# Transformer block with attention, gated recurrence and a gated feed-forward network

A Trainium2 kernel in Tile, and a series of changes to it. Each change is traced through the code, then its result is given.

The kernel projects a normalized input into four gated-recurrence heads and eight attention heads, joins their outputs in an output projection with residual and layer norm, and runs a gated feed-forward network whose large products are cut into seven block products. In the projections and the feed-forward products each float32 operand is split into a hi and a lo part, and each product is three matmuls (hi·hi, hi·lo, lo·hi) accumulated in PSUM. ScalarE and VectorE evacuate PSUM and, together with GpSimd, split operands and normalize, while DMAs from the sync and gpsimd queues load weights and pass intermediates through DRAM scratch such as `vdr`, `mixd`, `a1d` and `hd_`. Generators such as `qk_proj`, `early_out` and `first_parts` interleave later work with the current phase. Tile orders accesses by the dependencies it records, and tiles of one tag share slots in the order of their first writes.

## The inputs

The reference program's inputs, by name, type and shape:

~~~text
x: float32 [1, 1024, 1024]
ln_emb_g: float32 [1024]
ln_emb_b: float32 [1024]
w_in: float32 [1, 1024, 3592]
fox_f_bias: float32 [1, 8]
fox_norm_g: float32 [1, 512]
hgrn_lower_bounds: float32 [1, 512]
hgrn_norm_g: float32 [1, 512]
w_o: float32 [1, 1024, 1024]
ln_mix_g: float32 [1, 1024]
ln_mix_b: float32 [1, 1024]
w_up: float32 [1, 1024, 5632]
conv_w: float32 [1, 3, 5632]
conv_b: float32 [1, 5632]
w_down: float32 [1, 2816, 1024]
ln_ffn_g: float32 [1, 1024]
ln_ffn_b: float32 [1, 1024]
~~~

## The kernel

This version passes the check below. Parts that the changes do not touch are left out, as marked.

~~~python
import math
from contextlib import ExitStack
import numpy as np
import concourse.bass as bass
import concourse.tile as tile
from concourse import mybir
F32 = mybir.dt.float32
F32R = mybir.dt.float32r
BF16 = mybir.dt.bfloat16
U8 = mybir.dt.uint8
AF = mybir.ActivationFunctionType
ALU = mybir.AluOpType
AX = mybir.AxisListType
PSUM = bass.MemoryType.PSUM
P = 128
S = 1024
D = 1024
NT = S // P
KT = D // P
AW = 512
RW = 512
NAH = 8
NRH = 4
FF = 2816
NFF = FF // P
CH = 128
NCH = S // CH
KH = KT // 2
ALPHA = 2.0 ** 0.25
LN_EPS = 1e-5
RMS_EPS = 1e-6
NEG = -1.0e30
FCLIP = -41.5
GROUPS = [2] * 9 + [4]
NF = 6
NF3 = 8
LEVELS = [32, 64, 16, 8, 1, 4, 2]
LATE = 7
PADD = range(0, 14)
NSTF = 7
UPO = 1
LNT = ""
LNX = ('M', 'PS', 'P', 'P')
LNXP = (2, 3)
XG = 4
WOC = 1
WCA = 1
VIL = 2
VTB = (1, 0)
RV3 = 0
NFM4 = (5, 6, 5, 7)
EO = 1
SM1 = 0
POP = 0
PCUT = ((0, 512), (512, 1024), (0, 0), (0, 0))
HLE = 1
NFM = (6, 5, 4, 6)
RB = 1
RV = 1
RQH = 'p'
RQL = 'p'
PT0 = 8
PH = 1
XH = 1
XO = 8
XK = 8
LNO = ''
LNF = 'PM'
FPR = -60
TCUT = (0, 512, 768, 1024)
TOUT = (0, 256, 512, 768, 1024)
W1 = 4
NSTT = 8
PW = range(0, 20)
NH = 1
NL = 3
VPT = 0
XT = 1
LAG = 2
WOP = range(1, 8, 2)
WIP = (2, 4, 6)
FILLP = 0
FILLH = 60
KDTE = 'scalar'
LVE = "scalar"
ULE = 'scalar'
M0 = (3, 2, 1, 0)
EARLY = ('eq', 'eb0', 'eg', 'ea0')
PRT = ('eb1', 'ek')
FIRST = 12
DHE = 'vector'
DLE = 'pool'
KORD = [4, 5, 6, 7, 0, 1, 2, 3]
JOBS = [(7, KORD[:6]), (6, KORD[:6]), (5, KORD[:6]), (4, KORD[:6]), (7, KORD[6:]), (6, KORD[6:]), (5, KORD[6:]), (4, KORD[6:])]
MASKED = [16, 8, 4, 2, 1]
L2E = 0
MW = (len(MASKED) + 2) * 64
PP_FOX, PP_HG, PP_LB, PP_CB, PP_CW = 0, 4, 8, 12, 12 + 2 * NFF
PP_N = PP_CW + 3 * 2 * NFF
C_ID, C_ONE, C_BD, C_TRI, C_OH, C_RST = 0, 128, 256, 384, 512, 513
C_N = C_RST + S
class Groups:
    def __init__(self, pool, tag, order):
        self.t = {j: pool.tile([P, XG, S], F32R, name=tag, tag=f"{tag}{n}") for n, j in enumerate(order)}
    def __getitem__(self, key):
        p, k, c = key
        if isinstance(k, slice):
            return self.t[k.start // XG][p, k.start % XG:k.start % XG + k.stop - k.start, c]
        return self.t[k // XG][p, k % XG, c]
def body(tc, x, rows, fbias, pp, wi, wt, wo, wup, wdn, cst, msk, out):
# ... lines 111 to 116 left out
    def f(ap):
        return ap.bitcast(F32)
    top = ExitStack()
    with top:
        pool = lambda es, name, bufs=1, side="left", **kw: es.enter_context(
            tc.tile_pool(name=name, bufs=bufs, side=side, reuse_waits="tile", **kw))
# ... lines 123 to 134 left out
        def bigt():
            return big.tile([P, S], F32, name="pb", tag="pb")
        def smt(n):
            return small.tile([P, 512], F32, name=f"ps{n}", tag=f"ps{n}")
        def cyc():
            nsm[0] += 1
            return smt(nsm[0] % 4)
        ct = cp.tile([P, C_RST], F32, name="ct")
# ... lines 143 to 145 left out
        rst = cp.tile([P, S], F32, name="rst", tag="rst")
        ppt = cp.tile([P, PP_N], F32, name="ppt")
        mt = cp.tile([P, MW], U8, name="mt")
        idb = cp.tile([P, P], BF16, name="idb")
        trib = cp.tile([P, P], BF16, name="trib")
        half = cp.tile([P, 2], F32, name="half")
# ... lines 152 to 155 left out
        crow = cp.tile([P, S], F32R, name="crow", tag="crow")
        def late_consts():
# ... lines 158 to 160 left out
            mraw = wp.tile([P, S], F32, name="wraw", tag="wraw")
# ... lines 162 to 170 left out
        def split(hi, lo, src):
            nc.scalar.copy(hi, src)
            tt(lo, src, f(hi), ALU.subtract)
        def load_w(src, th="whi", tl="wlo"):
            raw = wp.tile([P, KT, P], F32, name="wraw", tag="wraw")
            nc.sync.dma_start(raw, src.rearrange("p (k c) -> p k c", k=KT))
            hi = wp.tile([P, KT, P], F32R, name="whi", tag=th)
            lo = (cp if tl == "rst" else wp).tile([P, KT, P], F32R, name="wlo", tag=tl)
# ... lines 179 to 184 left out
            return hi, lo
        def proj(src, ps, ah, al):
            hi, lo = load_w(src)
            for k in range(KT):
# ... lines 189 to 193 left out
                yield
        def proj_by_halves(src, ps, ah, al):
            w = load_w(src)
            for h in range(2):
                yield from proj_half(w, ps[:, h * 512:(h + 1) * 512], ah, al, h)
        last_mm = [None]
        def proj_half(w, ps, ah, al, h):
            hi, lo = w
            for k in range(KT):
                for n, (l, r) in enumerate(((hi, ah), (hi, al), (lo, ah))):
                    last_mm[0] = mm(ps, lhsT=l[:, k, :], rhs=r[:, k, h * 512:(h + 1) * 512],
                                    start=k == 0 and n == 0, stop=k == KT - 1 and n == 2)
                yield
        def ln_stats(pl, src, mode=""):
            st = pl.tile([P, 12], F32, name="lnst", tag="lnst", bufs=2)
            nc.vector.bn_stats(st[:, 0:6], src[:, 0:512])
            nc.vector.bn_stats(st[:, 6:12], src[:, 512:1024])
            mv = pl.tile([P, 4], F32, name="lnmv", tag="lnmv", bufs=2)
            nc.vector.bn_aggr(mv[:, 0:2], st)
            ln_rstd(mv, "P" in mode)
            return mv
        def ln_rstd(mv, pe):
            (nc.gpsimd.tensor_scalar if pe else ts)(mv[:, 1:2], mv[:, 1:2], LN_EPS, None, ALU.add)
            nc.gpsimd.tensor_tensor(mv[:, 2:3], mv[:, 1:2], mhalf, ALU.pow)
        def ln_shift(mv, minus):
            if minus:
                act(mv[:, 3:4], mv[:, 0:1], AF.Copy, scale=-1.0)
            else:
                stt(mv[:, 3:4], mv[:, 0:1], -1.0, mv[:, 2:3], ALU.mult, ALU.mult)
        def ln_scale(mv, y, x, g, minus):
            if minus:
                act(y, x, AF.Identity, bias=mv[:, 3:4])
                stt(y, y, mv[:, 2:3], g, ALU.mult, ALU.mult)
            else:
                act(y, x, AF.Identity, bias=mv[:, 3:4], scale=mv[:, 2:3])
                tt(y, y, g, ALU.mult)
        def layer_norm(pl, src, dst, g, b, add=tt, mode=None):
            mode = LNO if mode is None else mode
            mv = ln_stats(pl, src, mode)
            if "S" in mode:
                stt(dst, src, mv[:, 0:1], g, ALU.subtract, ALU.mult)
                stt(dst, dst, mv[:, 2:3], b, ALU.mult, ALU.add)
                return
            ln_shift(mv, "M" in mode)
            ln_scale(mv, dst, src, g, "M" in mode)
            add(dst, dst, b, ALU.add)
        def bcast_row(pl, r, name, tag=None):
            t = pl.tile([P, D], F32, name=name, tag=tag or name)
            nc.sync.dma_start(t, rows[r:r + 1, :].broadcast_to([P, D]))
            return t
# ... lines 244 to 255 left out
        ir = irp.tile([P, NT, RW], F32, name="ir")
        fa = irp.tile([P, NT, NAH], F32, name="fa")
        with ExitStack() as es:
# ... lines 259 to 262 left out
            def load_x(i):
                xin[i] = p2.tile([P, D], F32, name=f"xin{i}", tag="xin", bufs=3)
                nc.sync.dma_start(xin[i], x[i * P:(i + 1) * P, :])
            if XH:
                xin[0] = p2.tile([P, D], F32, name="xin0", tag="xin", bufs=3)
# ... lines 268 to 272 left out
            wih = p0.tile([P, KT, 520], F32R, name="wih")
            wil = p0.tile([P, KT, 520], F32R, name="wil")
            raws = []
            def load_wi(ks):
                for k in ks:
                    raw = wr.tile([P, 520], F32, name="wir", tag="wir")
                    nc.sync.dma_start(raw, wi[k])
                    raws.append(raw)
            if XH:
                g0, b0 = (p0.tile([P, D], F32, name=f"gb0{r}") for r in range(2))
# ... lines 283 to 292 left out
            def split_wi(ks):
                for k in ks:
                    nc.scalar.copy(wih[:, k, :], raws[k])
                    e_ = nc.gpsimd.tensor_tensor if k in WIP else tt
                    e_(wil[:, k, :], raws[k], f(wih[:, k, :]), ALU.subtract)
# ... lines 298 to 339 left out
        def cpq(e):
            return {"s": nc.scalar.copy, "v": nc.vector.tensor_copy, "p": nc.gpsimd.tensor_copy}[e]
        def subq(e):
            return nc.gpsimd.tensor_tensor if e == "p" else tt
        def qk_proj(p, o, getps, rawt=None):
            for nm, src, sca in (("q", wt[p], 0.125), ("k", wt[4 + p], 1.0)):
                w = load_w(src)
                hi = qkp.tile([P, S], F32R, name=nm + "h", tag=nm + "h")
                lo = qkp.tile([P, S], F32R, name=nm + "l", tag=nm + "l")
                for h in range(2):
                    hs = slice(h * 512, (h + 1) * 512)
                    ps = getps(h)
                    yield from proj_half(w, ps, xhi, xlo, h)
                    if rawt:
                        raw = rawt(h)
                        act(raw, ps, AF.Copy, scale=sca)
                        cpq(RQH)(hi[:, hs], raw)
                        subq(RQL)(lo[:, hs], raw, f(hi[:, hs]), ALU.subtract)
                    else:
                        act(hi[:, hs], ps, AF.Copy, scale=sca)
                        stt(lo[:, hs], ps, sca, f(hi[:, hs]), ALU.mult, ALU.subtract)
                o[nm + "h"], o[nm + "l"] = hi, lo
        qk = [dict() for _ in range(4)]
        def v_proj(p, getps, vtile, vstage, getpt, rawt=None):
            w = load_w(wt[20 + p])
            vt = vtile()
            def pj(h):
                ps = getps(h)
                yield from proj_half(w, ps, xhi, xlo, h)
                nc.scalar.copy(vt[:, h * 512:(h + 1) * 512], ps)
# ... lines 370 to 372 left out
            for h in range(2):
# ... lines 374 to 379 left out
                vs = vstage(h)
                vv = vs.rearrange("p (t n e) -> p t n e", t=4, n=2)
                pv = pt.rearrange("p (t n e) -> p t n e", t=4, n=2)
                if rawt and (RV3 if p == 3 else RV):
                    raw = rawt(h)
                    nc.scalar.copy(raw, pt)
                    pv = raw.rearrange("p (t n e) -> p t n e", t=4, n=2)
                    cpq(RQH)(vv[:, :, :, 0:64], pv)
                    subq(RQL)(vv[:, :, :, 64:128], pv, f(vv[:, :, :, 0:64]), ALU.subtract)
# ... lines 389 to 391 left out
                if p == 0:
                    nc.gpsimd.dma_start(vdr[h], f(vs))
                vres[p].append(vv)
                yield
        vres = [[] for _ in range(4)]
        def chain(*gens):
            for g in gens:
                yield from g
        gv = pool(qkp_es, "gv")
        ep_es = ExitStack()
        ep = pool(ep_es, "ep")
        def et(tag, dt=F32):
            return (gv if tag[0] == "g" else ep).tile([P, S], dt, name=tag, tag=tag)
        with ExitStack() as es:
# ... lines 406 to 408 left out
            lb = sm.tile([P, 6, NRH], F32, name="lb", bufs=1)
# ... lines 410 to 416 left out
            LBV = lb[:, 1]
# ... lines 418 to 423 left out
            fb = sm.tile([P, NAH], F32, name="fb")
            nc.sync.dma_start(fb, fbias.broadcast_to([P, NAH]))
            fbb = fb.rearrange("p (o h) -> p o h", o=1).broadcast_to([P, NT, NAH])
            zg = sm.tile([P, NT, NAH], F32, name="zg")
# ... lines 428 to 432 left out
            clin = sh.tile([P, S], F32, name="clin", tag="s")
# ... lines 434 to 439 left out
            con = sh.tile([P, S], F32, name="con", tag="s")
            nc.vector.memset(con[0:NAH], 1.0)
            cc = sh.tile([P, S], F32, name="cc", tag="s")
# ... lines 443 to 447 left out
            zr = sh.tile([P, S], F32, name="zr", tag="s")
# ... lines 449 to 454 left out
            def S_(name):
                return sh.tile([P, S], F32, name=name, tag="s")
# ... lines 457 to 490 left out
            def halves():
                return [cyc() for _ in range(2)]
            lvc = nc.scalar.copy if LVE == "scalar" else nc.vector.tensor_copy
            onesr = sm.tile([P, P], F32R, name="onesr", bufs=1)
            nc.scalar.copy(onesr, ones)
            def dsplit(hi, lo, src):
                (nc.scalar.copy if DHE == "scalar" else nc.vector.tensor_copy)(hi, src)
                (nc.gpsimd.tensor_tensor if DLE == "pool" else tt)(lo, src, f(hi), ALU.subtract)
            def colsum(ps, hi, lo):
                mm(ps, lhsT=onesr, rhs=hi, start=True, stop=False)
                mm(ps, lhsT=onesr, rhs=lo, start=False, stop=True)
            def hgrn(h):
                o = hd[h]
                k, b, q, gs, a = o["k"], o["b"], o["q"], o["g"], o["a"]
                V = lambda c: ir[:, c, h * P:(h + 1) * P]
                SC = et("g1").rearrange("p (c t) -> p c t", c=NCH)
                ph = sh.tile([P, S], F32R, name="dph", tag="s")
                pl = sh.tile([P, S], F32R, name="dpl", tag="s")
# ... lines 509 to 517 left out
                for lv in LEVELS:
# ... lines 519 to 539 left out
                    if lv == 2 and L2E:
# ... lines 541 to 545 left out
                        ph2 = sh.tile([P, S], F32R, name="dph", tag="s")
                        pl2 = sh.tile([P, S], F32R, name="dpl", tag="s")
# ... lines 548 to 558 left out
                    if lv == 1:
                        pp_ = sh.tile([P, 2, 512], F32R, name="dp1", tag="s")
# ... lines 561 to 606 left out
                el = sm.tile([P, NCH], F32, name="el", tag="el")
# ... lines 608 to 654 left out
                mh = sh.tile([P, S], F32R, name="mh", tag="s")
                ml = sh.tile([P, S], F32R, name="ml", tag="s")
# ... lines 657 to 660 left out
            def pjq(h):
                t = bigt()
                return t[:, 0:512]
# ... lines 664 to 666 left out
            for h in range(NRH):
                gp = hgrn_proj(h + 1) if h + 1 < NRH else chain(
                    qk_proj(0, qk[0], pjq),
                    v_proj(0, pjq, lambda: S_("vt"),
                           lambda h: sh.tile([P, S], F32R, name="vst", tag="s"),
                           (lambda h: cyc()) if VPT else lambda h: vpt.__next__()))
                for _ in hgrn(h):
                    for _ in range(NH if h + 1 < NRH else NL):
                        c0 = tc.cur_priority
                        tc.cur_priority = c0 + FILLH
                        next(gp, None)
                        tc.cur_priority = c0
                for _ in gp:
# ... lines 680 to 682 left out
        wol = Groups(xp, "xlo", range(KT // XG - 1, -1, -1))
        m3 = {}
        gb1 = []
        xrs = {}
        mxs = {}
        late = set()
        raws_wo = {}
        def fetch_wo(ki):
            raw = wp.tile([P, D], F32, name="wraw", tag="wlo" if ki in (2, 3) else "wraw")
            nc.sync.dma_start(raw, wo[KORD[ki]])
            raws_wo[ki] = raw
        def load_wo(ki):
            k = KORD[ki]
            raw = raws_wo.pop(ki)
            for c in range(WOC):
                cs = slice(c * D // WOC, (c + 1) * D // WOC)
                nc.scalar.copy(woh[:, k, cs], raw[:, cs])
                (nc.gpsimd.tensor_tensor if ki in WOP else tt)(wol[:, k, cs], raw[:, cs], f(woh[:, k, cs]), ALU.subtract)
            if ki + 4 < KT:
                fetch_wo(ki + 4)
        def load_rec(i, first=False):
            c = slice(i * P, (i + 1) * P)
            pl, tg = (cp, "rst") if first else (qkp, ("qh", "kh")[i % 2])
            mr = pl.tile([P, 2, 4, P], F32R, name="mr", tag=tg)
# ... lines 707 to 712 left out
        def load_att(i, n=3):
            c = slice(i * P, (i + 1) * P)
            if i == 7:
                ma = m3["ma"].tile([P, 2, 3, P], F32R, name="ma", tag="asq")
            else:
                ma = qkp.tile([P, 2, 3, P], F32R, name="ma", tag=("ql", "kl")[i % 2])
            for j in range(2):
                nc.sync.dma_start(f(ma[:, j, 0:n]), mixd[j, 0:n, :, c].rearrange("k p c -> p k c"))
            mxs[i, 1] = ma
        def load_late(i):
            c = slice(i * P, (i + 1) * P)
            if "late" not in m3:
                m3["late"] = m3["vp"].tile([P, 4, 2, P], F32R, name="m2", tag="vhl")
            nc.sync.dma_start(f(m3["late"][:, i % 4]), mixd[:, 2, :, c].rearrange("j p c -> p j c"))
            late.add(i)
        def lhs(i, j, k):
            if k >= 4:
                return mxs[i, 0][:, j, k - 4, :]
            if k == 2 and i in late:
                return m3["late"][:, i % 4, j]
            if k < 3:
                return mxs[i, 1][:, j, k, :]
            return m3["hl"][j][:, i * P:(i + 1) * P]
        def o_step(ps, i, h, k, first, last):
            hs = slice(h * 512, (h + 1) * 512)
            for n, (j, r) in enumerate(((0, woh), (0, wol), (1, woh))):
                mm(ps, lhsT=lhs(i, j, k), rhs=r[:, k, hs], start=first and n == 0, stop=last and n == 2)
        with ExitStack() as es:
# ... lines 741 to 745 left out
            def raw_half(h):
                if h == 0:
                    rq.append(cp.tile([P, S], F32, name="rq", tag="rst"))
                return rq[-1][:, h * 512:(h + 1) * 512]
# ... lines 750 to 753 left out
            for n in ("k21", "q11", "k11"):
                stk[1][n[0:2]] = sp.tile([P, S], F32R, name=n)
            us[0] = sp.tile([P, S], F32, name="u", tag="u")
            oht = cp.tile([P, S], F32R, name="oht", tag="crow")
            act(oht, rst, AF.Identity, scale=0.0, bias=ct[:, C_OH:C_OH + 1])
            def head_load(hd_):
# ... lines 760 to 777 left out
                if hd_ == 0:
                    vres[0].clear()
                    for hf in range(2):
                        vs = a2.tile([P, S], F32R, name="vst", tag="vhl")
                        nc.gpsimd.dma_start(f(vs), vdr[hf])
                        vres[0].append(vs.rearrange("p (t n e) -> p t n e", t=4, n=2))
            def scores(hd_, m):
                d = stk[hd_ % 2]
                prb = []
                for t in range(2):
                    i = 2 * m + t
                    n = (i + 1) * P
                    if m < SM1:
                        both = bigt() if t == 0 else both
                        ps = both[:, t * 512:(t + 1) * 512]
                    else:
                        ps = bigt()
                    qs = slice(i * P, (i + 1) * P)
                    for st_i, (qn, kn) in enumerate((("q1", "k1"), ("q2", "k2"))):
                        for h in range(0, n, 512):
                            w = min(512, max(256, n - h))
                            mm(ps[:, h:h + w], lhsT=d[qn][:, qs], rhs=d[kn][:, h:h + w],
                               start=st_i == 0, stop=st_i == 1 and h + 512 < n)
                    pe = mm(ps[:, i * P:n], lhsT=idb, rhs=trib, start=False, stop=True)
                    hook.append(pe.ins)
                    sml = cp.tile([P, 4], F32, name="sml", tag="sml", bufs=4)
                    nc.vector.tensor_reduce(sml[:, 0:1], ps[:, 0:n], AX.X, ALU.max, negate=True)
                    pr = et(PRT[t]) if m % 2 else a2.tile([P, 768], F32, name="pr", tag="pr")
                    act(pr[:, 0:n], ps[:, 0:n], AF.Exp, bias=sml[:, 0:1], accum_out=sml[:, 1:2])
                    prb.append((pr, sml, n))
                return prb
            def normalize(prb):
                for pr, sml, n in prb:
                    nc.vector.reciprocal(sml[:, 2:3], sml[:, 1:2])
                    ts(pr[:, 0:n], pr[:, 0:n], sml[:, 2:3], None, ALU.mult)
            def weighted(hd_, m, prb, u, fill):
# ... lines 814 to 817 left out
                for kb in range(0, nk, 2):
                    hi = a1.tile([P, 2, 2 * P], F32R, name="pth", tag=f"pth{kb}")
                    lo = a1.tile([P, 2, 2 * P], F32R, name="ptl", tag=f"ptl{kb}")
# ... lines 821 to 851 left out
                ul = a2.tile([64, 2 * P], F32, name="ul", tag="ul", bufs=1)
# ... lines 853 to 868 left out
            def pair_out(p, m, u):
                if p not in mhs:
                    mhs[p] = gv.tile([P, S], F32R, name="amh", tag="g0")
# ... lines 872 to 879 left out
            def pair3_out(m, u):
                if "hl" not in m3:
                    m3["hl"] = [wp.tile([P, S], F32R, name=f"m3{j}", tag="wlo") for j in range(2)]
                sq = a1.tile([P, S], F32, name="asq", tag="asq")
                rms_out(3, u, sq[:, 0:2 * P], *m3["hl"], m * 2 * P, (m + 1) * 2 * P)
            def jt():
                return smt(3)
            m3["vp"] = a2
            m3["ma"] = a1
            def pre_out():
                for ki in range(4):
                    fetch_wo(ki)
                xrs[7] = wp.tile([P, D], F32, name="xr", tag="whi")
                load_rec(7, True)
            def early_out():
# ... lines 895 to 897 left out
                for i, ks in JOBS:
                    while (2 not in done and 2 in ks) or (i < 7 and 7 not in loaded):
                        yield
                    new = (i, 1) not in mxs
                    if new:
                        if i < 7:
                            xrs[i] = wp.tile([P, D], F32, name="xr", tag="whi" if (i % 2 if XT else i > 5) else "wraw")
# ... lines 905 to 909 left out
                    if 3 in ks and not gb1:
                        gb1.append(bcast_row(gv, 2, "g1r", "g0"))
                        gb1.append(bcast_row(cp, 3, "b1r", "crow"))
                    for h in range(2):
                        hs = slice(h * 512, (h + 1) * 512)
                        ps = jt()
                        for ki, k in enumerate(ks):
                            if i == 7 and h == 0 and new:
                                load_wo(ki + 1)
                            while k == 3 and (3, i // 2) not in done:
                                yield
                            o_step(ps, i, h, k, ki == 0, k == ks[-1])
                            yield
                        if new:
# ... lines 924 to 934 left out
            def cpy(e):
                return nc.scalar.copy if e == "scalar" else nc.vector.tensor_copy
# ... lines 937 to 947 left out
            def mark(h):
                qready.add(h)
                yield from ()
# ... lines 951 to 954 left out
            for n in range(len(steps) + 1):
                cur = nxt
                nxt = None
                if n < len(steps):
                    h, m = steps[n]
                    if m == 3 and h % 2 == 0:
# ... lines 961 to 964 left out
                        if h < 6:
                            gp = chain(qk_proj(h // 2 + 1, qk[h // 2 + 1], lambda _: jt(), rawt),
                                       mark(h + 2),
                                       v_proj(h // 2 + 1, lambda _: jt(),
                                              lambda: a1.tile([P, S], F32, name="vt", tag="asq"),
                                              (lambda h: a2.tile([P, S], F32R, name="vst", tag="vhl")) if h == 2 else
                                              (lambda h: gv.tile([P, S], F32R, name="vst", tag=("g1", "g2")[h])), lambda h: smt(VTB[h]), rawt))
# ... lines 972 to 975 left out
                        if h:
                            us[h // 2] = sp.tile([P, S], F32, name="u", tag="u")
# ... lines 978 to 1008 left out
        X = {}
        def xcomb(pl, *names):
            for n in names:
                X[n] = [pl.tile([P, KH, 512], F32R, name=f"x{n}{q}", tag=f"x{n}{q}") for q in ("h", "l")]
        def unit(n, src, i):
            ps = cyc()
            for k in range(KH):
                tr = nc.tensor.transpose(out=ps[:, k * P:(k + 1) * P], in_=src[:, k * P:(k + 1) * P], identity=ident)
            psv = ps.rearrange("p (k c) -> p k c", k=KH)
            hi, lo = (t[:, :, i * P:(i + 1) * P] for t in X[n])
            nc.scalar.copy(hi, psv)
            tt(lo, psv, f(hi), ALU.subtract)
        L, R = slice(0, 512), slice(512, S)
# ... lines 1022 to 1025 left out
        EXTRA = []
        def slot():
            tags = slot_tags + EXTRA
            pl, tg = tags[slot_n[0] % len(tags)]
            slot_n[0] += 1
            return pl.tile([P, 2, KH, P], F32R, name="w", tag=tg)
        def prep(j):
            early = j == 0
            wa, wu = (pl.tile([P, KT, P], F32, name="wraw", tag=tg)
# ... lines 1035 to 1037 left out
            t12, t34 = (pl.tile([P, 2, KH, P], F32, name="wt", tag=tg)
# ... lines 1039 to 1044 left out
            return {1: b11, 2: b21, 3: b22, 4: t34[:, 1], 5: t12[:, 0], 6: t12[:, 1], 7: t34[:, 0]}
        def split_w(w, n):
            sl = slot()
            nc.scalar.copy(sl[:, 0], w[n])
            tt(sl[:, 1], w[n], f(sl[:, 0]), ALU.subtract)
            return sl
        w0 = prep(0)
        early_w = {n: split_w(w0, n) for n in (5, 4)}
        with ExitStack() as es:
            o2 = pool(es, "o2", 3)
            def second_half(i):
                y = xrs[4 + i]
                nc.gpsimd.dma_start(a1d[4 + i], y)
                unit("22", y[:, R], i)
                tt(y[:, R], y[:, L], y[:, R], ALU.add)
                unit("s1", y[:, R], i)
            s4s = {}
            def sums(i):
                y, z = xrs[i], xrs[4 + i]
                tt(z[:, R], z[:, R], y[:, L], ALU.subtract)
                tt(z[:, L], y[:, L], z[:, L], ALU.subtract)
                s4s[i] = f1a.tile([P, 512], F32, name="s4", tag="u2") if i == 0 else y[:, L]
                tt(s4s[i], y[:, R], z[:, R], ALU.subtract)
            for i in (3, 2, 1, 0):
                if i == 3:
                    xr = gv.tile([P, D], F32, name="xr", tag="g2")
                else:
                    xr = o2.tile([P, D], F32, name="xr", tag="xr")
# ... lines 1073 to 1077 left out
                for k, h in hk:
                    hs = slice(h * 512, (h + 1) * 512)
                    for nn, (j, r) in enumerate(((0, woh), (0, wol), (1, woh))):
                        last_mm[0] = mm(ps[:, hs], lhsT=lhs(i, j, k), rhs=r[:, k, hs],
                                        start=k == KORD[0] and nn == 0, stop=k == KORD[-1] and nn == 2)
                if i:
                    stt(xr, xr, ALPHA, ps, ALU.mult, ALU.add)
                    if i == 3:
                        layer_norm(cp, xr, xr, *gb1, mode="S")
                if i in (1, 2):
                    mv = cp.tile([P, 4], F32, name="lnmv", tag="lnmv", bufs=2)
                    act(ps, xr, AF.Copy, scale=1.0 / D, accum_out=mv[:, 0:1])
                    act(mv[:, 3:4], mv[:, 0:1], AF.Copy, scale=-1.0)
                    act(ps, xr, AF.Square, bias=mv[:, 3:4], accum_out=mv[:, 1:2])
                    ts(mv[:, 1:2], mv[:, 1:2], 1.0 / D, LN_EPS, ALU.mult, ALU.add)
                    nc.gpsimd.tensor_tensor(mv[:, 2:3], mv[:, 1:2], mhalf, ALU.pow)
                    stt(xr, xr, mv[:, 0:1], gb1[0], ALU.subtract, ALU.mult)
                    stt(xr, xr, mv[:, 2:3], gb1[1], ALU.mult, ALU.add)
                if i == 0:
                    st = cp.tile([P, 12], F32, name="lnst", tag="lnst", bufs=2)
                    mv = cp.tile([P, 4], F32, name="lnmv", tag="lnmv", bufs=2)
                    for h, hs in enumerate((L, R)):
                        stt(xr[:, hs], xr[:, hs], ALPHA, ps[:, hs], ALU.mult, ALU.add)
                        nc.vector.bn_stats(st[:, 6 * h:6 * h + 6], xr[:, hs])
                    nc.vector.bn_aggr(mv[:, 0:2], st)
                    ln_rstd(mv, False)
                    for hs in (L, R):
                        stt(xr[:, hs], xr[:, hs], mv[:, 0:1], gb1[0][:, hs], ALU.subtract, ALU.mult)
                    for hs in (L, R):
                        stt(xr[:, hs], xr[:, hs], mv[:, 2:3], gb1[1][:, hs], ALU.mult, ALU.add)
                nc.gpsimd.dma_start(a1d[i], xr)
                if i > 1:
# ... lines 1110 to 1121 left out
            XOF = {1: "11", 2: "12", 3: "s4", 4: "22", 5: "s1", 6: "s2", 7: "s3"}
            def product(sl, n, ps, first):
                xh, xl = X[XOF[n]]
                for k in range(KH):
                    with tc.issue_after(last_mm[0].ins):
                        for q, (wq, xq) in enumerate(((0, xh), (0, xl), (1, xh))):
                            last_mm[0] = mm(ps, lhsT=sl[:, wq, k], rhs=xq[:, k], start=bool(first and k == 0 and q == 0),
                                            stop=k == KH - 1 and q == 2, skip_group_check=True)
                    yield
# ... lines 1131 to 1133 left out
            class Gate:
                def __init__(self, p):
                    self.p, self.j = p, jorder[p]
                    self.w = prep(self.j) if p else w0
                    self.early = {} if p else early_w
                    pl = ups[p % 2]
                    self.a, self.u = (pl.tile([P, 2, 512], F32, name=f"c{n}", tag=f"c{n}") for n in "au")
                    sv = gv.tile([P, 2, 512], F32, name="sv", tag="g2" if p else "g0")
                    self.s1, self.u4 = sv[:, 0], sv[:, 1]
                    self.u2 = f1a.tile([P, 512], F32, name="u2", tag="u2")
                def mul(self, n, ps, first=True):
                    for _ in self.parts(n, ps, first):
                        pass
                def parts(self, n, ps, first=True):
                    return product(self.early[n] if n in self.early else split_w(self.w, n), n, ps, first)
                def conv(self, n):
                    y, c = self.y[n], (self.a, self.u)[n].rearrange("p h c -> p (h c)")
                    t = 2 * self.j + n
                    cw = lambda q: ppt[:, PP_CW + 3 * t + q:PP_CW + 3 * t + q + 1]
                    act(y, c, AF.Identity, scale=cw(2), bias=ppt[:, PP_CB + t:PP_CB + t + 1])
                    for d in (1, 2):
                        stt(y[:, d:], c[:, 0:S - d], cw(2 - d), y[:, d:], ALU.mult, ALU.add)
                def outs(self):
                    self.y = (qkp.tile([P, S], F32, name="ya", tag=("qh", "ql", "kh")[self.p % 3]),
                              qkp.tile([P, S], F32, name="yu", tag="kl"))
# ... lines 1159 to 1184 left out
                def first_parts(self, n):
                    a, u, s1, u2, s5 = self.a, self.u, self.s1, self.u2, self.u4
                    if n == 5:
                        yield from self.parts(5, u[:, 0])
                        nc.scalar.copy(s5, u[:, 0])
                    if n == 4:
                        yield from self.parts(4, a[:, 1])
                    if n == 1:
                        yield from self.parts(1, a[:, 0])
                        nc.scalar.copy(s1, a[:, 0])
                    if n == 6:
                        yield from self.parts(6, u[:, 1])
                        tt(u2, u[:, 1], s1, ALU.add)
                    if n == 2:
                        yield from self.parts(2, a[:, 0], False)
                    if n == 3:
                        yield from self.parts(3, u[:, 0], False)
                        tt(u[:, 0], u[:, 0], u2, ALU.add)
                    if n == 7:
                        yield from self.parts(7, u[:, 1], False)
                        tt(s1, u[:, 1], s1, ALU.add)
                        tt(u[:, 1], s5, s1, ALU.add)
                        tt(a[:, 1], a[:, 1], s1, ALU.add)
                        self.outs()
                        self.conv(1)
                        self.conv(0)
                        self.end()
                def first_step(self, n):
                    for _ in self.first_parts(n):
                        pass
                def end(self):
# ... lines 1216 to 1226 left out
                    sa, sb = (pl.tile([P, 2, 512], F32, name="sab", tag=tg)
# ... lines 1228 to 1232 left out
                    for n, src in ((1, ya.rearrange("p (n c) -> p n c", n=2)), (3, sa), (5, sb)):
                        nc.gpsimd.dma_start(hd_[n:n + 2, m].rearrange("n p c -> p n c"), src)
            g = Gate(0)
            def placed(n, src, i):
                with tc.issue_after(last_mm[0].ins):
                    unit(n, src, i)
            work = chain(g.first_parts(5), g.first_parts(4))
            for _ in range(2):
                next(work)
            for i in (3, 2, 1):
                for n, src in (("12", xrs[i][:, R]), ("s2", xrs[4 + i][:, R]), ("s4", s4s[i]), ("s3", xrs[4 + i][:, L])):
                    placed(n, src, i)
                    next(work, None)
            for _ in work:
                pass
            placed("11", xrs[0][:, L], 0)
            sums(0)
            placed("s2", xrs[4][:, R], 0)
            work = g.first_parts(1)
            for n, src in (("12", xrs[0][:, R]), ("s4", s4s[0]), ("s3", xrs[4][:, L])):
                next(work)
# ... lines 1254 to 1275 left out
        with ExitStack() as es:
# ... lines 1277 to 1279 left out
            NM = NFF // 2
            chunks = [(m, min(2, NM - m)) for m in range(0, NM, 2)]
            acc = dl.tile([P, NT, D], F32, name="acc")
            k0, k1 = ([(dr if c < 4 else dl).tile([P, n, D], F32, name=f"k{q}", tag=f"k{q}{c}")
# ... lines 1284 to 1287 left out
            def rt(n):
                pl, tg = ring[rn[0] % len(ring)]
                rn[0] += 1
                return pl.tile([P, n, 512], F32R, name="dw", tag=tg)
            an = [0]
            last_ld, last_lo = [None], [None]
            def fetch(dst, src):
                with tc.issue_after(last_ld[0].ins) if last_ld[0] is not None else ExitStack():
                    last_ld[0] = nc.sync.dma_start(dst, src)
            def bsum(dst, a, b):
                with tc.issue_after(last_lo[0].ins):
                    tt(dst, a, b, ALU.subtract)
            def araw(i, m, n):
                pl, tg = ((wp, "wraw"), (wp, "wraw"), (gv, "g0"))[an[0] % 3]
                an[0] += 1
                t = pl.tile([P, n, 512], F32, name="ar", tag=tg)
                fetch(t, hd_[i, m:m + n].rearrange("m p c -> p m c"))
                return t
            def dsplit2(raw, hi, lo):
                nc.scalar.copy(hi, raw)
                last_lo[0] = tt(lo, raw, f(hi), ALU.subtract)
                return hi, lo
            def load_k(q, c, hs):
                m, n = chunks[c]
                src = wdn[q * NM + m:q * NM + m + n].rearrange("m p c -> p m c")
                fetch((k0, k1)[q][c][:, :, hs], src[:, :, hs])
            dn = [pool(es, f"dn{q}", 1, ("left", "right")[q], space=PSUM) for q in range(2)]
            sets = [None, None]
            def fresh(q):
                sets[q] = [dn[q].tile([P, 512], F32, name=f"p{'sb'[q]}{n}", tag=f"ps{n}") for n in range(4)]
# ... lines 1318 to 1321 left out
            gb2 = []
            def final(i, hs, ps, first):
                pass
            def finish(i, t):
                st, mv = t
                yf = qkp.tile([P, S], F32, name="yf", tag=("ql", "kh", "kl")[i % 3])
                g2, b2 = gb2
                nc.vector.bn_aggr(mv[:, 0:2], st)
                ln_rstd(mv, "P" in LNF)
                if i >= NT - 1:
                    tc.cur_priority += FPR
                    for lo, hi in zip(TCUT, TCUT[1:]):
                        hs = slice(lo, hi)
                        stt(yf[:, hs], acc[:, i, hs], mv[:, 0:1], g2[:, hs], ALU.subtract, ALU.mult)
                    for lo, hi in zip(TOUT, TOUT[1:]):
                        hs = slice(lo, hi)
                        stt(yf[:, hs], yf[:, hs], mv[:, 2:3], b2[:, hs], ALU.mult, ALU.add)
                        nc.sync.dma_start(out[i * P:(i + 1) * P, hs], yf[:, hs])
                    return
                ln_shift(mv, "M" in LNF)
                for h in range(2):
                    hs = slice(h * 512, (h + 1) * 512)
                    ln_scale(mv, yf[:, hs], acc[:, i, hs], g2[:, hs], "M" in LNF)
                    gt_(yf[:, hs], yf[:, hs], b2[:, hs], ALU.add)
                    nc.sync.dma_start(out[i * P:(i + 1) * P, hs], yf[:, hs])
            def stats(i):
                return (f2.tile([P, 24], F32, name="fst", tag=f"fst{i}", bufs=1),
                        f2.tile([P, 4], F32, name="fmv", tag=f"fmv{i}", bufs=1))
            sts = {}
            def part(pr, c):
                n, ai, (q, hs), bset, first, last = pr
                m, nm = chunks[c]
                if n in pre:
                    load_k(pre[n][0], c, pre[n][1])
                ar = araw(ai, m, nm)
                if n == 5:
                    bsum(k0[c][:, :, L], k0[c][:, :, R], k0[c][:, :, L])
# ... lines 1359 to 1373 left out
            def residual(ts_, hs):
                for i in ts_:
                    fetch(acc[:, i, hs], a1d[i][:, hs])
            NCK = len(chunks)
# ... lines 1378 to 1382 left out
            for pr in seq:
                n, ai, (q, hs), bset, first, last = pr
                tiles = []
                if n == 4:
                    for c, (m, nm) in enumerate(chunks):
                        tt(k0[c][:, :, L], k1[c][:, :, L], k0[c][:, :, L], ALU.subtract)
                    for c, (m, nm) in enumerate(chunks):
                        pl = dr if c < 4 else dl
                        bt = pl.tile([P, 2, nm, 512], F32R, name="b7", tag=f"k1{c}")
                        dsplit2(k0[c][:, :, L], bt[:, 0], bt[:, 1])
                        ar = araw(ai, m, nm)
                        at = pl.tile([P, 2, nm, 512], F32R, name="a7", tag=f"k0{c}")
                        dsplit2(ar, at[:, 0], at[:, 1])
                        tiles.append((at[:, 0], at[:, 1], bt[:, 0], bt[:, 1]))
                    for t in range(4):
                        i = 4 + t
                        ps = sets[0][t]
                        cuts = (0, 256, 512) if t == 3 else (0, 512)
                        for lo, hi in zip(cuts, cuts[1:]):
                            cs = slice(lo, hi)
                            for c, (m, nm) in enumerate(chunks):
                                ah, al, bh, bl = tiles[c]
                                for z in range(nm):
                                    for l, r in ((ah, bh), (ah, bl), (al, bh)):
                                        lm = m + z == NM - 1 and l is al
                                        mm(ps[:, cs], lhsT=l[:, z, t * P:(t + 1) * P], rhs=r[:, z, cs],
                                           start=False, stop=lm, skip_group_check=True)
                            stt(acc[:, i, cs], acc[:, i, cs], ALPHA, ps[:, cs], ALU.mult, ALU.add)
                            for u in range(lo // 256, hi // 256):
                                nc.vector.bn_stats(sts[i][0][:, 6 * u:6 * u + 6], acc[:, i, u * 256:(u + 1) * 256])
                        finish(i, sts[i])
                    continue
                for c in range(0 if n not in (1, 5) else 2 if n == 5 else NCK, NCK):
                    part(pr, c)
                    if n == 5 and c == 2:
                        residual(range(4), L)
                        for t in range(4):
                            stt(acc[:, t, L], acc[:, t, L], ALPHA, sets[0][t], ALU.mult, ALU.add)
                if n == 5:
                    residual(range(8), R)
                if n == 2:
                    residual(range(4, 8), L)
                    for nm_, r_, (pl, tg) in (("g2", 4, (dl, "g2r")), ("b2", 5, (qkp, "qh"))):
                        gb2.append(bcast_row(pl, r_, nm_, tg))
                bk = sets[bset]
                for t in range(4):
                    a = lambda i, h_: acc[:, i, h_]
                    if n == 5:
                        stt(a(t, R), a(t, R), ALPHA, bk[t], ALU.mult, ALU.add)
                        stt(a(4 + t, R), a(4 + t, R), ALPHA, bk[t], ALU.mult, ALU.add)
                    if n == 6:
                        tt(a(t, R), bk[t], a(t, R), ALU.add)
                    if n == 2:
                        tt(a(t, L), bk[t], a(t, L), ALU.add)
                        sts[t] = stats(t)
                        nc.vector.bn_stats(sts[t][0][:, 0:6], acc[:, t, L])
                    if n == 7:
                        tt(a(4 + t, R), bk[t], a(4 + t, R), ALU.add)
                        sts[4 + t] = stats(4 + t)
                        for u in (2, 3):
# ... lines 1443 to 1469 left out
def kernel(**inputs):
# ... lines 1471 to 1474 left out
    def coltiles(m):
        n = m.shape[1] // P
        return m.reshape(KT, P, n, P).transpose(2, 1, 0, 3).reshape(n, P, KT * P)
# ... lines 1478 to 1501 left out
    for n, v in ins.items():
        v = np.ascontiguousarray(v)
        arrays[f"in_{n}_dram"] = v
        args.append(nc.dram_tensor(f"in_{n}_dram", v.shape, mybir.dt.from_np(v.dtype),
                                   kind="ExternalInput").ap())
    o = nc.dram_tensor("out_0_dram", (1, S, D), F32, kind="ExternalOutput").ap()
# ... lines 1508 to 1512 left out
~~~

## The check

Each version is built for the chip and then run in the instruction-level simulator with its race detector on. The run must end, and the outputs must be finite and agree with the reference within bounds. A version can fail by a data race (a PSUM bank conflict among them), a semaphore race, a deadlock, NaN or inf, wrong values, a read of memory that it has not written, or a refusal by the build. The simulator fills memory that was never written with NaN and refuses most reads of bytes that still belong to an earlier tile. Tile gives a tile its slot at its first write; tiles of one tag take their slots in the order in which the code first writes them, while other ready work may be reordered; a deadlock over slots is found when the kernel is built.

## Change 1, to the kernel above

~~~diff
--- before.py
+++ after.py
@@ -350,7 +350,7 @@
                     hs = slice(h * 512, (h + 1) * 512)
                     ps = getps(h)
                     yield from proj_half(w, ps, xhi, xlo, h)
-                    if rawt:
+                    if rawt and not (nm == "k" and h == 1):
                         raw = rawt(h)
                         act(raw, ps, AF.Copy, scale=sca)
                         cpq(RQH)(hi[:, hs], raw)
@@ -390,7 +390,7 @@
                     nc.scalar.copy(vv[:, :, :, 0:64], pv)
                     tt(vv[:, :, :, 64:128], pv, f(vv[:, :, :, 0:64]), ALU.subtract)
                 if p == 0:
-                    nc.gpsimd.dma_start(vdr[h], f(vs))
+                    nc.sync.dma_start(vdr[h], f(vs))
                 vres[p].append(vv)
                 yield
         vres = [[] for _ in range(4)]
@@ -686,9 +686,10 @@
         xrs = {}
         mxs = {}
         late = set()
+        late_ld = []
         raws_wo = {}
         def fetch_wo(ki):
-            raw = wp.tile([P, D], F32, name="wraw", tag="wlo" if ki in (2, 3) else "wraw")
+            raw = wp.tile([P, D], F32, name="wraw", tag={2: "wlo", 3: "whi"}.get(ki, "wraw"))
             nc.sync.dma_start(raw, wo[KORD[ki]])
             raws_wo[ki] = raw
         def load_wo(ki):
@@ -723,7 +724,7 @@
             c = slice(i * P, (i + 1) * P)
             if "late" not in m3:
                 m3["late"] = m3["vp"].tile([P, 4, 2, P], F32R, name="m2", tag="vhl")
-            nc.sync.dma_start(f(m3["late"][:, i % 4]), mixd[:, 2, :, c].rearrange("j p c -> p j c"))
+            late_ld.append(nc.sync.dma_start(f(m3["late"][:, i % 4]), mixd[:, 2, :, c].rearrange("j p c -> p j c")).ins)
             late.add(i)
         def lhs(i, j, k):
             if k >= 4:
@@ -779,7 +780,7 @@
                     vres[0].clear()
                     for hf in range(2):
                         vs = a2.tile([P, S], F32R, name="vst", tag="vhl")
-                        nc.gpsimd.dma_start(f(vs), vdr[hf])
+                        nc.sync.dma_start(f(vs), vdr[hf])
                         vres[0].append(vs.rearrange("p (t n e) -> p t n e", t=4, n=2))
             def scores(hd_, m):
                 d = stk[hd_ % 2]
@@ -908,8 +909,9 @@
                     else:
                         load_late(i)
                     if 3 in ks and not gb1:
-                        gb1.append(bcast_row(gv, 2, "g1r", "g0"))
-                        gb1.append(bcast_row(cp, 3, "b1r", "crow"))
+                        with tc.issue_after(late_ld[-1]):
+                            gb1.append(bcast_row(gv, 2, "g1r", "g0"))
+                            gb1.append(bcast_row(cp, 3, "b1r", "crow"))
                     for h in range(2):
                         hs = slice(h * 512, (h + 1) * 512)
                         ps = jt()
@@ -1338,11 +1340,10 @@
                         stt(yf[:, hs], yf[:, hs], mv[:, 2:3], b2[:, hs], ALU.mult, ALU.add)
                         nc.sync.dma_start(out[i * P:(i + 1) * P, hs], yf[:, hs])
                     return
-                ln_shift(mv, "M" in LNF)
                 for h in range(2):
                     hs = slice(h * 512, (h + 1) * 512)
-                    ln_scale(mv, yf[:, hs], acc[:, i, hs], g2[:, hs], "M" in LNF)
-                    gt_(yf[:, hs], yf[:, hs], b2[:, hs], ALU.add)
+                    stt(yf[:, hs], acc[:, i, hs], mv[:, 0:1], g2[:, hs], ALU.subtract, ALU.mult)
+                    stt(yf[:, hs], yf[:, hs], mv[:, 2:3], b2[:, hs], ALU.mult, ALU.add)
                     nc.sync.dma_start(out[i * P:(i + 1) * P, hs], yf[:, hs])
             def stats(i):
                 return (f2.tile([P, 24], F32, name="fst", tag=f"fst{i}", bufs=1),
@@ -1394,20 +1395,28 @@
                         at = pl.tile([P, 2, nm, 512], F32R, name="a7", tag=f"k0{c}")
                         dsplit2(ar, at[:, 0], at[:, 1])
                         tiles.append((at[:, 0], at[:, 1], bt[:, 0], bt[:, 1]))
+                    fresh(1)
+                    cs = slice(256, 512)
+                    stt(acc[:, 7, cs], acc[:, 7, cs], ALPHA, sets[0][3][:, cs], ALU.mult, ALU.add)
                     for t in range(4):
                         i = 4 + t
-                        ps = sets[0][t]
                         cuts = (0, 256, 512) if t == 3 else (0, 512)
                         for lo, hi in zip(cuts, cuts[1:]):
                             cs = slice(lo, hi)
+                            own = lo > 0
+                            ps = sets[1][3] if own else sets[0][t]
                             for c, (m, nm) in enumerate(chunks):
                                 ah, al, bh, bl = tiles[c]
                                 for z in range(nm):
                                     for l, r in ((ah, bh), (ah, bl), (al, bh)):
                                         lm = m + z == NM - 1 and l is al
                                         mm(ps[:, cs], lhsT=l[:, z, t * P:(t + 1) * P], rhs=r[:, z, cs],
-                                           start=False, stop=lm, skip_group_check=True)
-                            stt(acc[:, i, cs], acc[:, i, cs], ALPHA, ps[:, cs], ALU.mult, ALU.add)
+                                           start=bool(own and m + z == 0 and l is ah and r is bh), stop=lm,
+                                           skip_group_check=True)
+                            if own:
+                                tt(acc[:, i, cs], ps[:, cs], acc[:, i, cs], ALU.add)
+                            else:
+                                stt(acc[:, i, cs], acc[:, i, cs], ALPHA, ps[:, cs], ALU.mult, ALU.add)
                             for u in range(lo // 256, hi // 256):
                                 nc.vector.bn_stats(sts[i][0][:, 6 * u:6 * u + 6], acc[:, i, u * 256:(u + 1) * 256])
                         finish(i, sts[i])
~~~

The change reroutes the vdr copies to nc.sync, moves one fetch_wo tile to tag "whi", bypasses the raw stage for one half of k, orders the gb1 loads after late_ld[-1], shortens finish, and accumulates half a tile in sets[1][3]. Two things are to be checked: whether every "whi" tile gets its slot in written order, and whether acc[:, 7, 256:512] receives each partial sum and ALPHA exactly once.

`pre_out` writes the `fetch_wo(3)` tile before `xrs[7]` is made, and `xrs[5]` follows in the third job. `second_half` later reads both `xrs` tiles, so "whi" has at least two slots. `xrs[5]` needs `raws_wo[3]` released, and its readers sit in `load_wo(3)`, called at `ki` = 2 of the first job. The slot `fetch_wo(3)` takes comes from `load_w`'s `hi`, which `proj_half` finishes one matmul before `lo`. The order holds.

`residual(range(4, 8), L)` loads `acc[:, 7, 0:512]` unscaled. The new stt forms ALPHA·acc plus `sets[0][3][:, 256:512]`. Then 33 matmuls (NM = 11, three each) fill the tile from `fresh(1)`, the first alone with start, which by the Trainium skill's "PSUM — Partial Sum Buffer" clears the bank's bits and overwrites. `tt` adds that once, without ALPHA. Columns 0:256 keep their single stt.

`finish` still forms (acc − mean)·g2·rstd + b2. The raw bypass still writes `sca`·ps split into `hi` and `lo`. `late_ld` is filled by `load_late(7)` in the fifth job before `late_ld[-1]` is read, so the edge points to an instruction already traced. The `vdr` load waits for the stores by the dependency recorded on `vdr`, whichever queue issues them.

Verdict: it passes the check.

Result: the version passed the check.

## Change 2, to the kernel above

~~~diff
--- before.py
+++ after.py
@@ -1082,18 +1082,8 @@
                                         start=k == KORD[0] and nn == 0, stop=k == KORD[-1] and nn == 2)
                 if i:
                     stt(xr, xr, ALPHA, ps, ALU.mult, ALU.add)
-                    if i == 3:
-                        layer_norm(cp, xr, xr, *gb1, mode="S")
-                if i in (1, 2):
-                    mv = cp.tile([P, 4], F32, name="lnmv", tag="lnmv", bufs=2)
-                    act(ps, xr, AF.Copy, scale=1.0 / D, accum_out=mv[:, 0:1])
-                    act(mv[:, 3:4], mv[:, 0:1], AF.Copy, scale=-1.0)
-                    act(ps, xr, AF.Square, bias=mv[:, 3:4], accum_out=mv[:, 1:2])
-                    ts(mv[:, 1:2], mv[:, 1:2], 1.0 / D, LN_EPS, ALU.mult, ALU.add)
-                    nc.gpsimd.tensor_tensor(mv[:, 2:3], mv[:, 1:2], mhalf, ALU.pow)
-                    stt(xr, xr, mv[:, 0:1], gb1[0], ALU.subtract, ALU.mult)
-                    stt(xr, xr, mv[:, 2:3], gb1[1], ALU.mult, ALU.add)
-                if i == 0:
+                    layer_norm(cp, xr, xr, *gb1, mode="S")
+                else:
                     st = cp.tile([P, 12], F32, name="lnst", tag="lnst", bufs=2)
                     mv = cp.tile([P, 4], F32, name="lnmv", tag="lnmv", bufs=2)
                     for h, hs in enumerate((L, R)):
@@ -1145,7 +1135,7 @@
                     for _ in self.parts(n, ps, first):
                         pass
                 def parts(self, n, ps, first=True):
-                    return product(self.early[n] if n in self.early else split_w(self.w, n), n, ps, first)
+                    return product(self.early.pop(n, None) or split_w(self.w, n), n, ps, first)
                 def conv(self, n):
                     y, c = self.y[n], (self.a, self.u)[n].rearrange("p h c -> p (h c)")
                     t = 2 * self.j + n
@@ -1237,8 +1227,6 @@
                 with tc.issue_after(last_mm[0].ins):
                     unit(n, src, i)
             work = chain(g.first_parts(5), g.first_parts(4))
-            for _ in range(2):
-                next(work)
             for i in (3, 2, 1):
                 for n, src in (("12", xrs[i][:, R]), ("s2", xrs[4 + i][:, R]), ("s4", s4s[i]), ("s3", xrs[4 + i][:, L])):
                     placed(n, src, i)
~~~

The change uses layer_norm in mode "S" for every nonzero i in the output loop, makes parts pop its tile from self.early, and drops the two next(work) calls before the placed units. Two things are to be checked: whether each product step taken from work still finds its X operands written and PSUM tiles free, and whether self.early.pop(n, None) yields the prepared tile exactly once per n.

By `XOF`, `first_parts(5)` reads `X["s1"]` and `first_parts(4)` reads `X["22"]`, while the placed units write "12", "s2", "s4" and "s3". The kernel above already takes steps of `first_parts(5)` where the two calls stood, so "s1" is written there; `second_half` writes "22" before "s1" for each `i`, so both operands are written there, and later steps find them written too. `product` yields KH = 4 times, so `work` has 8 steps, and the loop makes 3 × 4 = 12 calls of `next(work, None)`. The products write the "ca" and "cu" tiles and the units write `cyc()` tiles, so neither takes the other's slot. `last_mm[0]` is already set by the output loop.

`early_w` has keys 5 and 4. `first_parts` calls `parts` once for each n, so each pop returns its tile once. For 1, 2, 3, 6 and 7, and for every n of a gate whose `self.early` is `{}`, pop gives None and `split_w` runs.

`layer_norm` in mode "S" takes mean and variance by `bn_stats`, adds `LN_EPS`, raises to `mhalf` and applies the same two stt forms as the removed lines.

Verdict: it passes the check.

Result: the version passed the check.

## Change 3, on top of change 1

~~~diff
--- before.py
+++ after.py
@@ -350,7 +350,7 @@
                     hs = slice(h * 512, (h + 1) * 512)
                     ps = getps(h)
                     yield from proj_half(w, ps, xhi, xlo, h)
-                    if rawt and not (nm == "k" and h == 1):
+                    if rawt:
                         raw = rawt(h)
                         act(raw, ps, AF.Copy, scale=sca)
                         cpq(RQH)(hi[:, hs], raw)
~~~

The change sends the second half of the k projection through the rawt staging tile again, like the other halves, instead of reading ps directly. Two things are to be checked: whether rq[-1] in raw_half is still the live "rst" tile when that half is written and read, and whether kh and kl for that half hold the same scaled split of ps.

`raw_half(0)` appends a new "rst" tile to `rq`, and `raw_half(1)` returns columns 512:1024 of `rq[-1]`. In `qk_proj` the k pass calls `rawt(0)` and then `rawt(1)`. Between them `qk_proj` itself runs only the first half's evacuation, `getps` and the eight steps of `proj_half`; no printed code that runs at its yields calls `raw_half`, and `chain` starts `v_proj` only after `qk_proj` has ended. So `rq[-1]` at the second call is the tile made for the first half of k. No new slot is asked for, and the slot cannot be released earlier, because a release depends on all accessors and the second half's write and reads are among them.

For that half, `act` writes `sca`·ps, with `sca` = 1.0, into `raw`. `RQH` and `RQL` are 'p', so GpSimd copies `raw` into `hi` and writes `raw` − `hi` into `lo`; it touches only SBUF. Whatever rounding the copy makes, `lo` is formed from the rounded `hi`, so the pair carries the same 512 columns of ps that the direct stt produced. `ps` is free once `act` has read it.

Verdict: it passes the check.

Result: the version passed the check.

## Change 4, to the kernel above

~~~diff
--- before.py
+++ after.py
@@ -1400,14 +1400,20 @@
                         cuts = (0, 256, 512) if t == 3 else (0, 512)
                         for lo, hi in zip(cuts, cuts[1:]):
                             cs = slice(lo, hi)
+                            own = lo > 0
+                            ps = sets[1][3] if own else sets[0][t]
                             for c, (m, nm) in enumerate(chunks):
                                 ah, al, bh, bl = tiles[c]
                                 for z in range(nm):
                                     for l, r in ((ah, bh), (ah, bl), (al, bh)):
                                         lm = m + z == NM - 1 and l is al
                                         mm(ps[:, cs], lhsT=l[:, z, t * P:(t + 1) * P], rhs=r[:, z, cs],
-                                           start=False, stop=lm, skip_group_check=True)
-                            stt(acc[:, i, cs], acc[:, i, cs], ALPHA, ps[:, cs], ALU.mult, ALU.add)
+                                           start=bool(own and m + z == 0 and l is ah and r is bh), stop=lm,
+                                           skip_group_check=True)
+                            if own:
+                                tt(acc[:, i, cs], ps[:, cs], acc[:, i, cs], ALU.add)
+                            else:
+                                stt(acc[:, i, cs], acc[:, i, cs], ALPHA, ps[:, cs], ALU.mult, ALU.add)
                             for u in range(lo // 256, hi // 256):
                                 nc.vector.bn_stats(sts[i][0][:, 6 * u:6 * u + 6], acc[:, i, u * 256:(u + 1) * 256])
                         finish(i, sts[i])
~~~

The change accumulates columns 256:512 of the last down-projection tile in sets[1][3] with its own start flag, and adds that to acc with tt instead of the ALPHA stt. Two things are to be checked: whether acc[:, 7, 256:512] already carries ALPHA and the partial sum of sets[0][3] at that add, and whether sets[1][3] is free of earlier uses when its first matmul writes.

`residual(range(4, 8), L)` loads `acc[:, 7, 0:512]` from `a1d` unscaled. The branches for n == 5, 6, 2 and 7 touch tiles 4 to 7 only in columns R, so ALPHA can reach these columns only in the n == 4 loop. Every matmul there had start False into `sets[0][t]`, continuing a sum already open in that bank, and the one stt brought both that sum and ALPHA into `acc`. For t == 3 and `lo` = 256, `own` is now true. The 33 matmuls go to `sets[1][3]`, and `tt` adds only their result. Nothing in this loop reads `sets[0][3][:, 256:512]` any more, and `acc` is never multiplied by 2 ** 0.25 there.

`sets[1][3]` itself is in order: its earlier readers are traced before, the bank dependency makes the first matmul wait for them, and start overwrites.

The break is therefore in `acc[:, 7, 256:512]`. `bn_stats` and `finish` normalize it, so output rows 896 to 1023 come out wrong, most of all in columns 256 to 511.

Verdict: it gives wrong values.

Result: the version gave wrong values.

~~~text
output 0 (1, 1024, 1024): relative error 3.900e-02 (under 2e-2 is asked for); farthest at (0, 911, 394): -0.7993196249008179 for -1.7840254306793213
~~~

## Change 5, on top of change 1

~~~diff
--- before.py
+++ after.py
@@ -909,9 +909,8 @@
                     else:
                         load_late(i)
                     if 3 in ks and not gb1:
-                        with tc.issue_after(late_ld[-1]):
-                            gb1.append(bcast_row(gv, 2, "g1r", "g0"))
-                            gb1.append(bcast_row(cp, 3, "b1r", "crow"))
+                        gb1.append(bcast_row(gv, 2, "g1r", "g0"))
+                        gb1.append(bcast_row(cp, 3, "b1r", "crow"))
                     for h in range(2):
                         hs = slice(h * 512, (h + 1) * 512)
                         ps = jt()
~~~

The change removes the tc.issue_after(late_ld[-1]) block, so the two bcast_row loads of gb1 have no ordering edge to the last load_late. Two things are to be checked: whether the slot waits of g1r on "g0" and b1r on "crow" can end wherever these loads stand in the nc.sync queue, and whether both rows have landed before the normalization reads gb1.

Among the printed lines, "g0" is first written by the `amh` tiles of `pair_out`, then by `g1r`, and later by `sv` of `Gate(0)`. "crow" is written by `crow`, then `oht`, then `b1r`. The removed block changes none of that order. A tile gets its slot only after the old holder's release, and that release depends on every access to the holder. So when either load is placed on nc.sync, whatever its slot wait needs has been placed before it, and a load queued behind it cannot be what it waits for. `load_late` writes "vhl", so it shares neither slot.

`bcast_row` writes `t` by `nc.sync.dma_start`, and the layer norm reads `gb1[0]` and `gb1[1]`. That is a recorded write-then-read on each tile, so the layer norm's reads wait for the full completion count of each DMA. The edge that `tc.issue_after` adds carries no semaphore. It ordered issue behind `late_ld[-1]` and never stood for the arrival of the rows, so both rows still land before they are read.

Verdict: it passes the check.

Result: the version passed the check.

## Change 6, on top of change 1

~~~diff
--- before.py
+++ after.py
@@ -390,7 +390,7 @@
                     nc.scalar.copy(vv[:, :, :, 0:64], pv)
                     tt(vv[:, :, :, 64:128], pv, f(vv[:, :, :, 0:64]), ALU.subtract)
                 if p == 0:
-                    nc.sync.dma_start(vdr[h], f(vs))
+                    nc.gpsimd.dma_start(vdr[h], f(vs))
                 vres[p].append(vv)
                 yield
         vres = [[] for _ in range(4)]
~~~

The change issues the store of vs into vdr[h] from nc.gpsimd instead of nc.sync, while the load back in head_load stays on nc.sync. Two things are to be checked: whether the load of vdr[hf] waits for the completed store from the other queue, and whether the slot of vs stays held until that store has read it.

The store writes `vdr[h]` for h = 0 and 1, and `head_load` reads `vdr[hf]` by `nc.sync.dma_start` when `hd_ == 0`. No printed line sets a semaphore between them. In the version it starts from, both ran on nc.sync, and the Trainium skill's "DMA: Bandwidth & Descriptors" states that a shared queue does not order a DMA that reads what an earlier one wrote; only waiting for the first one's full completion count does. So the order already rested on the dependency recorded between the write and the read of `vdr`. That wait follows the store to the gpsimd queue.

For p == 0 the call in the recurrence loop passes no `rawt`, so `nc.scalar.copy` and `tt` fill `vv`, and the store then reads all of `vs`, an `sh` tile of tag "s". The store is an accessor of that tile, so the next "s" tile that takes the slot waits until it has finished. The store takes no slot itself, and the data it waits for come from the copy and the subtract, both traced before it, so likely no circle forms.

Verdict: it passes the check.

Result: the version passed the check.

## Change 7, on top of change 2

~~~diff
--- before.py
+++ after.py
@@ -1415,6 +1415,8 @@
                 bk = sets[bset]
                 for t in range(4):
                     a = lambda i, h_: acc[:, i, h_]
+                    if n == 1:
+                        stt(a(t, L), a(t, L), ALPHA, bk[t], ALU.mult, ALU.add)
                     if n == 5:
                         stt(a(t, R), a(t, R), ALPHA, bk[t], ALU.mult, ALU.add)
                         stt(a(4 + t, R), a(4 + t, R), ALPHA, bk[t], ALU.mult, ALU.add)
~~~

The change adds, for n == 1, an stt that scales acc[:, t, L] by ALPHA and adds bk[t]. Two things are to be checked: whether acc[:, t, L] has been loaded by residual before this stt reads it, and whether ALPHA and the partial sum in sets[0][t] enter acc[:, t, L] exactly once, given the stt at c == 2 of n == 5.

`acc = dl.tile([P, NT, D], F32, name="acc")` only declares the tile, and the printed writes into its columns L for tiles 0 to 3 begin with `residual(range(4), L)`, inside the n == 5 iteration at c == 2. The stt right after it takes `sets[0][t]`, the sum that the n == 1 product left, since n == 1 has no consumer of its own. That fits n == 1 standing before n == 5 in `seq`, whose lines are left out; its part loop is `range(NCK, NCK)`, which is empty, and the code goes straight on to `bk = sets[bset]`.

The new stt for t = 0 therefore reads `acc[:, 0, 0:512]` when no load of it has been traced. Those bytes still belong to an earlier tile of the memory that `acc` is laid over, and the simulator refuses the read there.

ALPHA would not enter twice: the later `fetch` overwrites `acc[:, t, L]` completely before the n == 5 stt scales it. On a chip the stray result would be replaced and the output unharmed; the rule against reading unwritten bytes is what breaks.

Verdict: it reads memory that it has not written, or goes out of bounds.

Result: the version read memory that it had not written, or went out of bounds.

~~~text
RuntimeError: Attempt to read data for sbuf tensor acc_9432 (id: 1059) accessed memory that's potentially conflicting with
  - x22h_5811 (line 1012, 
~~~
